# A change to a kernel

A Trainium2 kernel in raw Bass. Each change is traced through the code before it is run; then its result is given, and at the end why.

## The inputs

From the reference program:

~~~python
D_MODEL = 1024
BATCH = 1
SEQ = 512
DEPTH = 1
GRID_W = 64
CTX_LEN = 256
N_MOD = 6
DIFF_HEADS = 4
DIFF_DH = 64
DIFF_VD = 2 * DIFF_DH
ATTN_WIDTH = DIFF_HEADS * DIFF_VD
HY_WIDTH = D_MODEL - ATTN_WIDTH
HY_ORDER = 2
HY_DIRS = 2
HY_EMB_DIM = 33
HY_BANDS = (HY_EMB_DIM - 1) // 2
HY_FILTER_ORDER = 64
HY_DECAY_TARGET = 1e-2
HY_FAST_DECAY_PCT = 0.3
HY_SLOW_DECAY_PCT = 1.5
Q_COLS = DIFF_HEADS * 2 * DIFF_DH
K_COLS = Q_COLS
V_COLS = ATTN_WIDTH
HY_COLS = (HY_ORDER + 1) * HY_WIDTH
IN_COLS = Q_COLS + K_COLS + V_COLS + HY_COLS
MIX_WIDTH = ATTN_WIDTH + HY_WIDTH
D_FF = 2816
SHORT_CONV = 3
ROPE_BASE = 10000.0
QBLOCK = 128
EPS = 1e-6
F32 = jnp.float32
MEM_LEN = 256
MIX_WIDTH_2 = D_MODEL
HGRN_WIDTH = MIX_WIDTH_2 // 2
MLSTM_WIDTH = MIX_WIDTH_2 - HGRN_WIDTH
HGRN_HEADS = 4
HGRN_HEAD_DIM = HGRN_WIDTH // HGRN_HEADS
MLSTM_HEADS = 4
MLSTM_HEAD_DIM = MLSTM_WIDTH // MLSTM_HEADS
CONV_WIDTH = 5
XATTN_HEADS = 4
XATTN_HEAD_DIM = D_MODEL // XATTN_HEADS
CHUNK = 64
def setup_inputs(seed=0):
    out = dict(first_inputs(seed))
    for name, value in second_inputs(seed + 1).items():
        if name != "x":
            out[name + "_2"] = value
    return out
def setup_inputs(seed=0):
    import zlib
    import numpy as np
    out = dict(_drawn_inputs(seed))
    spreads = {}
    factors = {'norm_mix': 8.0,
     'norm_ffn': 8.0,
     'lam_q1': 8.0,
     'lam_k1': 8.0,
     'lam_q2': 3.715,
     'lam_k2': 24.747,
     'subln': 8.0,
     'hy_conv_b': 8.0,
     'hy_freq': 8.0,
     'hy_norm': 8.0,
     'ffn_conv_b': 8.0,
     'norm_xattn_2': 8.0,
     'norm_mem_2': 7.825,
     'hgrn_norm_2': 2.779,
     'mlstm_conv_b_2': 8.0,
     'mlstm_norm_2': 3.15,
     'norm_mlp_2': 6.518}
    for name, (base, spread) in spreads.items():
        noise = np.random.default_rng([zlib.crc32(name.encode()), seed]).standard_normal(out[name].shape)
        drawn = base * np.exp(spread * noise) if base else spread * noise
        out[name] = __import__('jax').numpy.asarray(drawn.astype(out[name].dtype))
    for name, factor in factors.items():
        out[name] = (out[name] * factor).astype(out[name].dtype)
    return out
~~~

## The kernel

This version passes the check below. Parts that the changes do not touch are left out, as marked.

~~~python
import math
from contextlib import ExitStack
import concourse.bass as bass
from concourse import mybir
import numpy as np
F32 = mybir.dt.float32
I32 = mybir.dt.int32
ALU = mybir.AluOpType
ACT = mybir.ActivationFunctionType
AX = mybir.AxisListType.X
P = 128
D = 1024
L = 512
CTX = 256
MEM = 256
KD = D // P
NT = L // P
HEADS = 4
DH = 64
KEYS = CTX + L
FFT = KEYS // P
HW = 512
HC = HW // P
# ... lines 24 to 41 left out
PCOL = {}
# ... lines 43 to 48 left out
NCON = 0
for _n, _w in CONSTS:
# ... lines 51 to 82 stand in the diff
            j += [f"norm_o_{(n - 3) // NT}"]
    for o in range(2):
# ... lines 85 to 92 stand in the diff
    j += ["norm_ffn"]
# ... lines 94 to 101 left out
    for n, kind in enumerate(slabs2):
# ... lines 103 to 154 left out
    return out
# ... lines 156 to 164 stand in the diff
        s += [("up", n, f"up_{4 * n + 3}") for n in range(a, a + FFH[half] // 2)]
# ... lines 166 to 170 left out
    s += [("xo", n, f"out3_{4 * n + 3}") for n in range(2)]
# ... lines 172 to 183 stand in the diff
def norm_plan():
# ... lines 185 to 205 left out
    dft_z = np.concatenate([np.cos(arg), -np.sin(arg)], axis=1).astype(f32)
    arg = turns(odd, half, 4 * L)
    idft = (np.concatenate([np.cos(arg), -np.sin(arg)]) / L).astype(f32)
    times = np.linspace(0.0, 1.0, L, dtype=f32)[taps]
    return {"dft_k": dft_k, "dft_z": dft_z, "idft_y": idft, "neg_taps": np.ascontiguousarray(-times.reshape(NT, P).T)}
def two_blocks(nc, io, out_dram):
    tables = {n: nc.inline_tensor(v, name="table_" + n).ap() for n, v in transform_tables().items()}
    jobs = job_plan()
    slabs, slab_list = slab_plan()
    norms = norm_plan()
# ... lines 216 to 218 left out
    with ExitStack() as ctx:
        def sb(name, shape, dt=F32):
            return ctx.enter_context(nc.sbuf_tensor(name, shape, dt))
        sems = {}
        def sem(name):
            if name not in sems:
                sems[name] = ctx.enter_context(nc.semaphore(name))
            return sems[name]
# ... lines 227 to 233 left out
        con = sb("consts", [P, NCON])
        ones = sb("ones", [P, P])
        masks = sb("level_masks", [P, len(LEVELS), P], mybir.dt.uint8)
        silu = sb("silu_c", [P, KD, 2])
        mod = sb("mod", [P, 48, 2])
        gain_x = sb("gain_x", [P, KD])
# ... lines 240 to 242 left out
        lam = sb("lam", [P, 4])
        stat = sb("softmax_stats", [P, 2, 16])
        refs = sb("hgrn_refs", [P, 4, 16])
# ... lines 246 to 251 stand in the diff
            return arena[:, a:a + n, :]
        def parts(name, a, n):
            return nc.alloc_sbuf_tensor_at(name, [P, n, 512], R32, offset=arena_at + 4 * 512 * a)[:]
        def tile(a):
            return arena[:, a, :]
# ... lines 257 to 262 left out
        def cc(name):
# ... lines 264 to 270 stand in the diff
        ctxT = words(8, KD * CTX).rearrange("p (k t) -> p k t", k=KD)
        Kre = [tiles(16 + 9 * o, 4) for o in range(2)]
        Kim = [tiles(20 + 9 * o, 4) for o in range(2)]
# ... lines 274 to 280 stand in the diff
        hc = words(52, KD * CTX).rearrange("p (k t) -> p k t", k=KD)
# ... lines 282 to 288 stand in the diff
        Y = tiles(70, 8)
        sin_u, sin_n = tile(70), tile(71)
        hT = [tile(72), tile(73), tile(74)]
        dec = [tile(75), tile(76)]
# ... lines 293 to 295 left out
        cos, sin = tile(82), tile(83)
# ... lines 297 to 299 left out
        lam_in = words(80, 4 * DH).rearrange("p (a d) -> p a d", a=4)
# ... lines 301 to 309 stand in the diff
        xn, xn_lo, xn_hi = tiles(48, 8), parts("xn_lo", 48, 8), parts("xn_hi", 58, 8)
# ... lines 311 to 357 left out
        rstd_ready, normed = sem("rstd_ready"), sem("normed")
        def full(eng, name):
            eng.wait_ge(psum_full, jobs[name] + 1)
            return PS[jobs[name] % 8]
        def done(eng, name):
            eng.wait_ge(psum_full, jobs[name] + 1)
        def free(ins, name):
            ins.then_inc(psum_free[jobs[name] % 8], 1)
        def evicted(eng, name):
            eng.wait_ge(psum_free[jobs[name] % 8], jobs[name] // 8 + 1)
        def conditions(s):
            return 2 if s < 4 else 1
        def loaded(eng, name):
            eng.wait_ge(sem("ld_" + name), 16)
# ... lines 372 to 377 left out
        def high(kind, n):
# ... lines 379 to 385 stand in the diff
        for name, k, n in sq_list:
# ... lines 387 to 398 left out
        def _(sp):
            def load(dst, src, name):
                sp.dma_start(dst, src).then_inc(sem("ld_" + name), 16)
# ... lines 402 to 411 left out
            def put(s, dst, src):
                h = dst.shape[1] // 2
                for a, b in ((0, h), (h, dst.shape[1])):
                    sp.dma_start(dst[:, a:b], src[:, a:b]).then_inc(w_landed[s % 2], 16)
            def slab(kind, n, w, c0):
                s = slabs[kind, n][0]
# ... lines 418 to 427 stand in the diff
            load(tiles(82, 2), io["rope"].rearrange("(a p) t -> p a t", p=P), "rope")
# ... lines 429 to 431 left out
            slab("q", 0, io["w_in"], 0)
# ... lines 433 to 447 stand in the diff
            def up_slab(s, n):
                k = k8(s).rearrange("p k (a c) -> p k a c", a=2)
                for a in range(2):
                    src = up_v[:, :, a, 256 * n:256 * n + 256] if isinstance(n, int) else up_v[:, :, a, bass.ds(256 * n, 256)]
                    sp.dma_start(k[:, :, a, :], src).then_inc(w_landed[s % 2], 16)
# ... lines 453 to 499 left out
        def _(pe):
            mm = nc.tensor.matmul
            nxt = [0]
            def open_bank(name):
                n = jobs[name]
                if n >= 8:
                    pe.wait_ge(psum_free[n % 8], n // 8)
                return PS[n % 8]
            def begin(name):
                assert jobs[name] == nxt[0], (name, jobs[name], nxt[0])
                return open_bank(name)
            def end(ins):
                ins.then_inc(psum_full, 1)
                nxt[0] += 1
            def landed(kind, n):
                s = slabs[kind, n][0]
                pe.wait_ge(w_landed[s % 2], 32 * (s // 2 + 1))
                return W[:, s % 2, :].rearrange("p (k c) -> p k c", k=KD)
# ... lines 518 to 532 left out
            def product(name, w, m, rhs, width=L, kk=KD):
                ps = begin(name)
                for k in range(kk):
                    ins = mm(ps[:, 0:width], w[:, k, P * m:P * m + P], rhs[:, k, 0:width], start=k == 0, stop=k == kk - 1)
                end(ins)
            def split_slab(kind, n):
                pe.wait_ge(w_lo, 2 * split_no[kind, n] + 2)
                s, _, end_ = slab_halves(kind, n)[1]
                k = end_ // 256 if kind == "down" else KD
                return [w[:, 0:end_].rearrange("p (k c) -> p k c", k=k) for w in (high(kind, n), W_lo[:, s, :])]
# ... lines 543 to 555 left out
            def split_product(name, w, m, op, x2, width=L, order=range(KD)):
                ps = begin(name)
                c = slice(P * m, P * m + P)
                for n, k in enumerate(order):
                    operand(op, k)
                    ins = mm3(ps[:, 0:width], w[0][:, k, c], w[1][:, k, c], x2[0][:, k, 0:width], x2[1][:, k, 0:width],
                              n == 0, n == KD - 1)
                end(ins)
# ... lines 564 to 576 left out
            def first_products(kind, op, x2, width=L, middle=None, at=KD):
                w = split_slab(kind, 0)
                hi, lo = (lambda k, m, w_=w_: w_[:, k, P * m:P * m + P] for w_ in w)
# ... lines 580 to 593 stand in the diff
            loaded(pe, "w123")
            ps = begin("h1")
            end(mm(ps[0:64, :], w123[0:33, 0:64], posT[0:33, :].rearrange("p (i e) -> p e i", e=2), start=True, stop=True))
            for n in (1, 2):
# ... lines 598 to 605 stand in the diff
                for t in range(NT):
                    for d in range(2):
# ... lines 608 to 616 stand in the diff
                for parity in range(2):
                    ps = begin(f"K{'EO'[parity]}{c}_{o}_{m}")
# ... lines 619 to 646 stand in the diff
                    rotate("q")
                ps = begin(f"v_{t}")
                op, hi, lo, a = ("hc", hc_hi, hc_lo, P * t) if t < 2 else ("hx1", hx1_hi, hx1_lo, P * (t - 2))
                for k in range(KD):
# ... lines 651 to 656 stand in the diff
                    ps = begin(f"wt_{h}_{t}_{n}")
# ... lines 658 to 661 left out
            pe.wait_ge(sem("rope_done"), 2 * HEADS)
            for m in range(HEADS):
                evicted(pe, f"kc_{m}")
            for n in range(HEADS * NT + 3):
# ... lines 666 to 671 left out
                                   kall[64 * m:64 * m + 64, h, 384 * e:384 * e + 384], start=True, stop=True))
# ... lines 673 to 686 stand in the diff
# ... lines 687 to 696 left out
            for o in range(2):
# ... lines 698 to 706 left out
                for m in range(HC):
                    for d, c in enumerate(("Zre", "Zim")):
# ... lines 709 to 712 left out
# ... lines 713 to 720 stand in the diff
# ... lines 721 to 1009 left out
        def _(act):
            A = nc.scalar.activation
            def copy(out, name, src):
                full(act, name)
                free(A(out, src, ACT.Copy), name)
            def log_exp_tables():
                act.preload_act_table_set("natural_log_exp_and_others")
            def split_w(kind, n):
                s = slabs[kind, n][0]
                act.wait_ge(w_landed[s % 2], 32 * (s // 2 + 1))
                for s_, a, b in slab_halves(kind, n):
                    A(high(kind, n)[:, a:b], W[:, s_, a:b], ACT.Copy).then_inc(w_hi, 1)
            def split_x(dst, src, bias=None):
                f = ACT.Copy if bias is None else ACT.Identity
                A(dst, src, f, **({} if bias is None else {"bias": bias})).then_inc(x_hi, 1)
            def norm_squares(name, src, width=L, before=None):
# ... lines 1026 to 1029 left out
                for k in range(n):
# ... lines 1031 to 1042 left out
                    A(dst[:, 0:width], src(k), ACT.Square).then_inc(sq_ready, 1)
            def norm_factor(name, width=L, features=D):
                first = norms[name][0]
                ps = full(act, name)
                if first:
                    act.wait_ge(normed, first)
                free(A(rstd[:, 0:width], ps[:, 0:width], ACT.Ln, scale=1.0 / features, bias=eps[:]), name)
                evicted(act, name)
                A(rstd[:, 0:width], rstd[:, 0:width], ACT.Exp, scale=-0.5).then_inc(rstd_ready, 1)
# ... lines 1052 to 1096 stand in the diff
                    if n:
                        act.wait_ge(sem("rope_done"), m + 1)
                    free(A(raw[:, m, :], ps[:], ACT.Copy), f"{c}_{m}")
            heads_out("k", 0)
            for m in range(HEADS):
# ... lines 1102 to 1113 stand in the diff
                        done(act, f"o_{h - 1}")
                    copy(wT[n][:, :, P * t:P * t + P], f"wt_{h}_{t}_{n}",
# ... lines 1116 to 1123 stand in the diff
                st = stat[:, n % 2, :]
                for m in (1, 0):
                    if m == 0 and n >= 2:
                        done(act, f"wt_{(n - 2) // NT}_{(n - 2) % NT}_1")
                    for e in range(2):
                        name = f"s_{h}_{t}_{m}_{e}"
                        ps = full(act, name)
                        A(abuf[n % 2][:, m, 384 * e:384 * e + 384], ps[:, 0:384], ACT.Exp, bias=st[:, 6 + m:7 + m],
                          scale=DH ** -0.5, accum_out=st[:, 8 + 2 * m + e:9 + 2 * m + e]).then_inc(
                              psum_free[jobs[name] % 8], 1)
            for n in range(HEADS * NT + 3):
                if n < HEADS * NT:
                    attention_exp(n)
# ... lines 1137 to 1143 stand in the diff
                        act.wait_ge(normed, norms[f"norm_o_{h - 1}"][0] + 1)
# ... lines 1145 to 1158 left out
            norm_stat("norm_hy", lambda k: u[:, k, :], features=HW, before=lambda k: act.wait_ge(sem("z_done"), HC + k + 1))
# ... lines 1160 to 1206 left out
                    gelu_tiles(half, 2, u_, None if u_ < last - 1 else ("down", 4 * half))
# ... lines 1208 to 1472 left out
        def _(dve):
# ... lines 1474 to 1481 left out
            def normalise(name, src, gain, dst, width=L, before=None):
                first, n = norms[name]
                rstd_is(name)
                for k in range(n):
                    if before:
                        before(k)
                    V.scalar_tensor_tensor(dst(k), src(k), gain(k), rstd[:, 0:width], ALU.mult, ALU.mult).then_inc(normed, 1)
            def split_w(kind, n):
                no = split_no[kind, n]
                for i, (s, a, b) in enumerate(slab_halves(kind, n)):
                    dve.wait_ge(w_hi, 2 * no + i + 1)
                    V.tensor_tensor(W_lo[:, s, a:b], W[:, s, a:b], high(kind, n)[:, a:b].bitcast(F32), ALU.subtract).then_inc(w_lo, 1)
            def split_x(name, k, lo, value, hi, shift=None):
                dve.wait_ge(x_hi, operand_no[name, k] + 1)
                if shift is None:
                    ins = V.tensor_tensor(lo, value, hi.bitcast(F32), ALU.subtract)
                else:
                    ins = V.scalar_tensor_tensor(lo, value, shift, hi.bitcast(F32), ALU.add, ALU.subtract)
                return ins.then_inc(x_lo, 1)
# ... lines 1501 to 1519 left out
            def spectrum_pair(o, c, m):
# ... lines 1521 to 1526 left out
                else:
# ... lines 1528 to 1541 stand in the diff
                    pf, pd = Psum_f[o][:, t, :], Diff_f[o][:, t, :]
                    n = 2 * (NT * o + t)
                    ps = full(dve, f_)
                    dve.wait_ge(sem("dec_ready"), n + 1)
                    V.tensor_tensor(pf, ps[:], dec[0], ALU.mult).then_inc(psum_free[jobs[f_] % 8], 1)
                    evicted(dve, f_)
                    ps = full(dve, b_)
                    dve.wait_ge(sem("dec_ready"), n + 2)
                    V.tensor_tensor(hb, ps[:], dec[1], ALU.mult).then_inc(psum_free[jobs[b_] % 8], 1)
                    evicted(dve, b_)
                    if t == 0:
                        link(V.memset(hb[0:1, :], 0.0))
# ... lines 1554 to 1606 stand in the diff
# ... lines 1607 to 1614 left out
                V.scalar_tensor_tensor(w, abuf[n % 2][:, 1, :], st[:, 14:15], w, ALU.mult, ALU.add).then_inc(sem("w_ready"), 1)
# ... lines 1616 to 1632 left out
            for n in range(HEADS * NT):
                if n + 1 < HEADS * NT:
# ... lines 1635 to 1646 stand in the diff
            for o, c, m in SPECTRA:
                evicted(dve, f"KO{c}_{o}_{m}")
            def fold(o, c):
# ... lines 1650 to 1653 left out
                V.tensor_tensor(folded[:, c, 0, :], z[:, 0:256], z[:, 511:255:-1], ALU.add).then_inc(sem("fold_done"), 1)
                V.tensor_tensor(folded[:, c, 1, :], z[:, 0:256], z[:, 511:255:-1], ALU.subtract).then_inc(sem("fold_done"), 1)
            dve.wait_ge(normed, sum(norms[f"norm_o_{HEADS - 1}"]))
            for c in range(HC):
                fold(0, c)
            for o in range(2):
                if o:
                    done(dve, "y_0_3")
                for m in range(HC):
# ... lines 1663 to 1672 left out
                    if m == HC - 1:
                        dve.wait_ge(sem("spec"), 2 * (HC * o + m + 1))
                        V.tensor_tensor(Y[:, m, :], Y[:, m, :], ta, ALU.subtract).then_inc(sem("y_last"), 1)
# ... lines 1676 to 1683 stand in the diff
                for c in range(HC):
# ... lines 1685 to 1697 left out
            normalise("norm_hy", lambda k: u[:, k, :], lambda k: pc("hy_norm", k), lambda k: mix[:, 4 + k, :])
# ... lines 1699 to 1705 stand in the diff
                free(V.scalar_tensor_tensor(x[:, m, :], ps[:], mod[:, 16 + m, 0:1], x[:, m, :], ALU.mult, ALU.add), f"out_{m}")
                if m % 4 == 0:
                    split_w(*(("out", 1) if m == 0 else ("up", 0)))
            link(V.scalar_tensor_tensor(gain_f[:], mod[:, 32:40, 0], 1.0, pc("norm_ffn", 0, 8), ALU.add, ALU.mult))
# ... lines 1710 to 1762 left out
                    gate_tiles(half, 2, u_, None if u_ < last - 1 else ("down", 4 * half))
# ... lines 1764 to 2074 left out
        def _(pool):
            G = nc.gpsimd
            G.memset(eps[:], EPS)
            G.memset(ones[:], 1.0).then_inc(sem("ones_ready"), 1)
            def load(dst, src, name):
                pool.dma_start(dst, src).then_inc(sem("ld_" + name), 16)
            def add_squares(name, width=L):
                first, n = norms[name]
                acc = tile(norm_acc[name])[:, 0:width]
                for k in range(1, n - 1):
                    i = first + k
                    pool.wait_ge(sq_ready, i + 1)
# ... lines 2087 to 2093 stand in the diff
                for m in range(HC - 1):
# ... lines 2095 to 2099 left out
                    G.tensor_tensor(Y[:, 4 + m, :], Y[:, 4 + m, :], tb, ALU.add).then_inc(sem("y_added"), 1)
# ... lines 2101 to 2161 left out
    con = np.zeros((P, NCON), f32)
# ... lines 2163 to 2187 left out
    delta = np.abs(np.linspace(fast, slow, 4 * HW, dtype=f32))
# ... lines 2189 to 2197 left out
    idft = np.concatenate([ire, iim]).astype(f32)
# ... lines 2199 to 2206 left out
        lo, hi = PCOL[name]
# ... lines 2208 to 2235 left out
    io = {n: nc.dram_tensor("in_" + n, v.shape, mybir.dt.from_np(v.dtype), kind="ExternalInput").ap() for n, v in arrays.items()}
# ... lines 2237 to 2240 left out
~~~

## The check

Each version is built for the chip and then run in the instruction-level simulator with its race detector on. The run must end, and the outputs must be finite and agree with the reference within bounds. A version can fail by a data race, a semaphore race, a deadlock, NaN or inf, wrong values, a read of memory that it has not written, or a refusal by the build. The simulator fills memory that was never written with NaN and refuses most reads of bytes that still belong to an earlier tile.

## Change 1, to the kernel above

~~~diff
--- before.py
+++ after.py
@@ -51,32 +51,39 @@
     CCOL[_n] = (NCON, NCON + _w)
     NCON += _w
 V_ORDER = list(range(FFT))
-HY_STEPS = [n for n in range(HEADS * NT) if n % NT != 2]
+HY_STEPS = {2: 4, 3: 5, 5: 6, 6: 7, 7: 8, 9: 9, 10: 10, 11: 11}
+STEP_MOD = {12: 8, 14: 9, 15: 10, 17: 11}
+SUMMED_MODS = (4, 5, 6, 7)
 XQ_STEPS = [3, 5, 8, 10]
 XO_SPLIT_0, XO_SPLIT_1 = 6, 15
 SPECTRA = [(o, c, m) for o in range(2) for c in ("re", "im") for m in range(2)]
-STEP_MOD = {6: 4, 10: 5, 14: 6, 17: 7}
-CONV_MOD = {(0, 1): 8, (0, 3): 9, (1, 1): 10, (1, 3): 11}
 def job_plan():
     j = []
-    j += ["h1", "h2", "mod_0", "h3", "mod_1", "norm_x"]
-    for o in range(2):
-        j += [f"h4_{o}_{t}_{d}" for t in range(NT) for d in range(2)] + [f"mod_{2 + o}"]
-    for o, c, m in SPECTRA:
+    j += ["h1", "h2", "mod_0", "h3"]
+    j += [f"h4_0_{t}_{d}" for t in range(NT) for d in range(2)] + ["modc_0", "mod_1"]
+    j += [f"h4_1_{t}_{d}" for t in range(NT) for d in range(2)] + ["modc_1", "norm_x"]
+    for n, (o, c, m) in enumerate(SPECTRA):
+        if n == 4:
+            j += ["mod_2", "mod_3"]
         j += [f"KE{c}_{o}_{m}", f"KO{c}_{o}_{m}"]
+        if n == 4:
+            j += ["modc_2", "modc_3"]
     j += ["norm_ctx"]
-    j += [f"k_{m}" for m in range(HEADS)] + [f"kc_{m}" for m in range(HEADS)] + [f"krot_{m}" for m in range(HEADS)]
-    j += [f"q_{m}" for m in range(HEADS)]
+    j += [f"k_{m}" for m in range(HEADS)] + [f"kc_{m}" for m in range(HEADS)]
+    j += ["q_0"] + [f"krot_{m}" for m in range(HEADS)] + ["q_1", "modc_4", "q_2", "q_3", "modc_5"]
     j += [f"v_{t}" for t in V_ORDER[:2]] + [f"qrot_{m}" for m in range(HEADS)] + [f"v_{t}" for t in V_ORDER[2:]]
+    j += ["modc_6"] + [f"hy_{m}" for m in range(HC)] + ["modc_7"]
     for n in range(HEADS * NT + 3):
         if n < HEADS * NT:
             j += [f"s_{n // NT}_{n % NT}_{m}_{e}" for m in (1, 0) for e in range(2)]
         if 2 <= n < HEADS * NT + 2:
             j += [f"wt_{(n - 2) // NT}_{(n - 2) % NT}_{e}" for e in range(2)]
         if n in HY_STEPS:
-            j += [f"hy_{HY_STEPS.index(n)}"]
+            j += [f"hy_{HY_STEPS[n]}"]
         if n in STEP_MOD:
             j += [f"mod_{STEP_MOD[n]}"]
+        if n - 1 in STEP_MOD:
+            j += [f"modc_{STEP_MOD[n - 1]}"]
         if n >= 2 and (n - 2) % NT == NT - 1:
             j += [f"o_{(n - 2) // NT}"]
         if n >= 3 and (n - 3) % NT == NT - 1:
@@ -85,8 +92,6 @@
         j += [f"zt_{o}_{t}" for t in range(NT)]
         for m in range(HC):
             j += [f"Zre_{o}_{m}", f"Zim_{o}_{m}"]
-            if (o, m) in CONV_MOD:
-                j += [f"mod_{CONV_MOD[o, m]}"]
         j += [f"y_{o}_{m}" for m in range(HC)]
     j += ["norm_hy"]
     j += [f"out_{m}" for m in range(KD)]
@@ -156,9 +161,8 @@
 def slab_plan():
     s = [(f"mod", n, f"mod_{n}") for n in range(4)]
     s += [("k", 0, "kc_3"), ("q", 0, "q_3"), ("v", 0, f"v_{V_ORDER[-1]}")]
-    for n in range(3):
-        s += [("hy", n, f"hy_{4 * n + 3}"), ("mod", 4 + n, f"mod_{4 + n}")]
-    s += [("mod", n, f"mod_{n}") for n in range(7, 12)]
+    s += [("hy", n, f"hy_{4 * n + 3}") for n in range(3)]
+    s += [("mod", n, f"mod_{n}") for n in range(8, 12)]
     s += [("out", n, f"out_{4 * n + 3}") for n in range(2)]
     for half in range(2):
         a = FFH[0] // 2 * half
@@ -172,12 +176,12 @@
     for q in range(MQ):
         s += [(kind, n, f"{kind}_{4 * n + 3}") for kind in ("mup", "mdown") for n in (2 * q, 2 * q + 1)]
     return {(k, n): (i, last) for i, (k, n, last) in enumerate(s)}, [x for x in s]
-SPLIT_KINDS = ("v", "q", "out", "up", "down", "out2", "xk", "xv", "xq", "xo", "mup", "mdown")
+SPLIT_KINDS = ("k", "v", "q", "out", "up", "down", "out2", "xk", "xv", "xq", "xo", "mup", "mdown")
 FB_SPLIT = 1
 IN2_SPLIT = 3
 def split_plan(slab_list):
     return {k: i for i, k in enumerate([(k, n) for k, n, _ in slab_list
-                                        if k in SPLIT_KINDS or (k == "in2" and n < IN2_SPLIT)])}
+                                        if k in SPLIT_KINDS or (k == "in2" and n < IN2_SPLIT) or (k, n) == ("hy", 0)])}
 def operand_plan():
     rest = [(n, k) for n in ("hx1", "hc", "mix", "ffn", "hx", "mix2", "mem", "xa", "ao", "mlp") for k in range(KD)]
     return {k: i for i, k in enumerate(rest)}
@@ -246,6 +250,7 @@
         eps = sb("eps", [P, 1])
         neg_taps = sb("neg_taps", [P, NT])
         pool_note = sb("pool_note", [P, 1])
+        mod_note = sb("mod_note", [P, 1])
         rstd = sb("rstd", [P, 512])
         PS = [ctx.enter_context(nc.psum_tensor(f"bank{b}", [P, 512], F32)) for b in range(8)]
         def tiles(a, n):
@@ -264,7 +269,7 @@
             a, b = CCOL[name]
             return con[:, a:b]
         ident = cc("ident")
-        Kdft = tiles(0, 4)
+        Kdft = tiles(12, 4)
         Zdft = words(4, 2 * 1024).rearrange("p (t f) -> p t f", t=2)
         Bdft = words(8, 8 * 256).rearrange("p (f t) -> p f t", f=8)
         folded = words(12, 4 * 512).rearrange("p (c d t) -> p c d t", c=HC, d=2)
@@ -274,7 +279,10 @@
         u = tiles(34, 12)
         Psum_f = [tiles(34, 4), tiles(42, 4)]
         Diff_f = [tiles(38, 4), tiles(52, 4)]
-        raw, rot_a, rot_b = tiles(34, 4), tiles(38, 4), tiles(42, 4)
+        raw = tiles(34, 4)
+        rot_a, rot_b = [tile(38), tile(39)], [tile(42), tile(43)]
+        mod_ring = [tile(a) for a in (40, 41, 44, 45)]
+        mod_acc = mod_row = [tile(24), tile(33)]
         w4 = words(46, 2048)
         kall = words(46, HEADS * KEYS).rearrange("p (m t) -> p m t", m=HEADS)
         qT = tiles(52, 4)
@@ -282,7 +290,7 @@
         delta = words(56, 2048)
         vall = tiles(56, 6)
         posT, w123 = tile(60), tile(61)
-        xin = tiles(62, 8)
+        xin = tiles(0, 8)
         zt = tiles(56, 4)
         mix = tiles(62, 8)
         hx1 = tiles(70, 8)
@@ -301,9 +309,9 @@
         lam_prod = words(81, 2 * DH).rearrange("p (a d) -> p a d", a=2)
         x = tiles(70, 8)
         W_hi = parts("weights_hi", 0, 16).rearrange("p (s a) c -> p s (a c)", s=2)
-        W_hi_in = {"v": parts("weights_hi_v", 0, 8).rearrange("p a c -> p (a c)"),
-                   "q": parts("weights_hi_q", 62, 8).rearrange("p a c -> p (a c)")}
-        hx1_lo, hx1_hi = parts("hx1_lo", 70, 8), parts("hx1_hi", 8, 8)
+        W_hi_in = {kind: parts("weights_hi_" + kind, a, 8).rearrange("p a c -> p (a c)")
+                   for kind, a in (("k", 62), ("q", 8), ("v", 62), ("hy", 8))}
+        hx1_lo, hx1_hi = parts("hx1_lo", 70, 8), parts("hx1_hi", 0, 8)
         hc_lo, hc_hi = (parts(n, a, 4).rearrange("p a c -> p (a c)").rearrange("p (k t) -> p k t", k=KD)
                         for n, a in (("hc_lo", 52), ("hc_hi", 78)))
         mix_lo, mix_hi = parts("mix_lo", 62, 8), parts("mix_hi", 46, 8)
@@ -379,7 +387,7 @@
             if kind in W_hi_in:
                 return W_hi_in[kind]
             return W_hi_in2[n % 2] if kind == "in2" else W_hi[:, slabs[kind, n][0] % 2, :]
-        norm_acc = {"norm_hy": 60, "norm_ffn": 80, "norm_mid": 80, "norm_mem": 83, "norm_xa": 83, "norm_mlp": 83, "norm_fin": 83}
+        norm_acc = {"norm_x": 50, "norm_ctx": 51, "norm_hy": 60, "norm_ffn": 80, "norm_mid": 80, "norm_mem": 83, "norm_xa": 83, "norm_mlp": 83, "norm_fin": 83}
         norm_names = list(norms)
         sq_list = [(name, k, n) for name, (first, n) in norms.items() for k in range(n)]
         sq_count, c_ = [], {True: 0, False: 0}
@@ -418,10 +426,10 @@
                 slot_free(s)
                 put(s, k8(s), rows(w, c0, 512))
             slab("mod", 0, io["w_mod"], 0)
+            load(w4[0:64, :], io["hy_w4"], "w4")
+            load(delta, io["delta"].partition_broadcast(P), "delta")
             load(xin, io["xT"].rearrange("(k p) t -> p k t", p=P), "x")
             slab("mod", 1, io["w_mod"], 512)
-            load(w4[0:64, :], io["hy_w4"], "w4")
-            load(delta, io["delta"].partition_broadcast(P), "delta")
             load(Kdft, tables["dft_k"].rearrange("(t p) f -> p t f", p=P), "dft_k")
             load(lam_in, io["lam"].partition_broadcast(P).rearrange("p (a d) -> p a d", a=4), "lam")
             load(ctxT, io["ctxT"].rearrange("(k p) t -> p k t", p=P), "ctx")
@@ -433,15 +441,12 @@
             slab("v", 0, io["w_in"], 1024)
             for n in range(3):
                 slab("hy", n, io["w_in"], 1536 + 512 * n)
-                if n == 0:
-                    done(sp, f"v_{V_ORDER[-1]}")
-                    load(Zdft, tables["dft_z"].rearrange("(t p) f -> p t f", p=P), "dft_z")
-                slab("mod", 4 + n, io["w_mod"], 512 * (4 + n))
-            for n in range(7, 12):
+            sp.wait_ge(sem("hx1_whole"), KD)
+            load(Zdft, tables["dft_z"].rearrange("(t p) f -> p t f", p=P), "dft_z")
+            for n in range(8, 12):
                 slab("mod", n, io["w_mod"], 512 * n)
-                if n == 7:
-                    done(sp, f"wt_{HEADS - 1}_{NT - 1}_1")
-                    load(Bdft, tables["idft_y"].rearrange("(f p) t -> p f t", p=P), "idft")
+            done(sp, f"wt_{HEADS - 1}_{NT - 1}_1")
+            load(Bdft, tables["idft_y"].rearrange("(f p) t -> p f t", p=P), "idft")
             for n in range(2):
                 slab("out", n, io["w_out"], 512 * n)
             up_v = io["ffn_w_up"].rearrange("(k p) (a c) -> p k a c", p=P, a=2)
@@ -580,14 +585,25 @@
                 together([open_bank(f"{kind}_{m}") for m in range(4)], hi, lo, x2,
                          lambda k: pe.wait_ge(x_hi, operand_no[op, k] + 1), lambda k: operand(op, k), end, middle, at, width)
             def modulation(s):
-                n = conditions(s)
                 if s == 0:
                     pe.wait_ge(sem("silu_ready"), 1)
                 w = landed("mod", s)
                 ps = begin(f"mod_{s}")
-                for m in range(4):
-                    for k in range(KD):
-                        ins = mm(ps[:, 2 * m:2 * m + n], w[:, k, P * m:P * m + P], silu[:, k, 0:n], start=k == 0, stop=k == KD - 1)
+                for k in range(KD):
+                    ins = mm(ps[0:2, :], silu[:, k, :], w[:, k, :], start=k == 0, stop=k == KD - 1)
+                end(ins)
+            def modulation_columns(s):
+                ps = begin(f"modc_{s}")
+                if s in SUMMED_MODS:
+                    pe.wait_ge(sem("mod_summed"), s - SUMMED_MODS[0] + 1)
+                    for m in range(4):
+                        ins = mm(ps[:, 2 * m:2 * m + 1], mod_acc[s % 2][:, P * m:P * m + P], ones[:, 0:1], start=True, stop=True)
+                else:
+                    if s == 0:
+                        loaded(pe, "con")
+                    evicted(pe, f"mod_{s}")
+                    for m in range(4):
+                        ins = nc.tensor.transpose(ps[:, 2 * m:2 * m + 2], mod_row[s % 2][0:2, P * m:P * m + P], ident[0:2, 0:2])
                 end(ins)
             pe.wait_ge(sem("ones_ready"), 1)
             loaded(pe, "pos")
@@ -598,8 +614,8 @@
                 pe.wait_ge(sem("sin_done"), n)
                 ps = begin(f"h{n + 1}")
                 end(mm(ps[0:64, :], w123[0:64, 64 * n:64 * n + 64], hT[n - 1][0:64, :], start=True, stop=True))
-                modulation(n - 1)
-            norm_sum("norm_x")
+                if n == 1:
+                    modulation(0)
             pe.wait_ge(sem("sin_done"), 3)
             loaded(pe, "w4")
             for o in range(2):
@@ -608,9 +624,15 @@
                         ps = begin(f"h4_{o}_{t}_{d}")
                         end(mm(ps[:], hT[2][0:64, P * t:P * t + P], w4[0:64, 512 * (2 * o + d):512 * (2 * o + d) + 512],
                                start=True, stop=True))
-                modulation(2 + o)
+                modulation_columns(o)
+                if o == 0:
+                    modulation(1)
+            norm_sum("norm_x")
             loaded(pe, "dft_k")
-            for o, c, m in SPECTRA:
+            for n, (o, c, m) in enumerate(SPECTRA):
+                if n == 4:
+                    modulation(2)
+                    modulation(3)
                 pe.wait_ge(sem("filter_ready"), NT * (o + 1))
                 src = (Psum_f if c == "re" else Diff_f)[o]
                 f0 = (256 if c == "im" else 0) + P * m
@@ -619,28 +641,26 @@
                     for t in range(2):
                         ins = mm(ps[:], Kdft[:, 2 * parity + t, f0:f0 + P], src[:, 2 * parity + t, :], start=t == 0, stop=t == 1)
                     end(ins)
+                if n == 4:
+                    modulation_columns(2)
+                    modulation_columns(3)
             norm_sum("norm_ctx", CTX)
-            w = landed("k", 0)
-            loaded(pe, "con")
-            banks = [open_bank(f"k_{m}") for m in range(HEADS)]
-            for k in range(KD):
-                pe.wait_ge(sem("shifted"), k + 1)
-                for m, ps in enumerate(banks):
-                    ins = mm(ps[:], w[:, k, P * m:P * m + P], hx1[:, k, :], start=k == 0, stop=k == KD - 1)
-                    if k == KD - 1:
-                        end(ins)
-            pe.wait_ge(sem("shifted"), 2 * KD)
+            first_products("k", "hx1", (hx1_hi, hx1_lo))
+            w = split_slab("k", 0)
             for m in range(HEADS):
-                product(f"kc_{m}", w, m, hc, CTX)
+                split_product(f"kc_{m}", w, m, "hc", (hc_hi, hc_lo), CTX)
             def rotate(c):
                 for m in range(HEADS):
                     evicted(pe, f"{c}_{m}")
                     ps = begin(f"{c}rot_{m}")
                     end(mm(ps[:], cc("swap"), raw[:, m, :], start=True, stop=True))
-            rotate("k")
             w = split_slab("q", 0)
             for m in range(HEADS):
                 split_product(f"q_{m}", w, m, "hx1", (hx1_hi, hx1_lo))
+                if m == 0:
+                    rotate("k")
+                elif m % 2:
+                    modulation_columns(4 + m // 2)
             w = split_slab("v", 0)
             for n, t in enumerate(V_ORDER):
                 if n == 2:
@@ -651,6 +671,11 @@
                     operand(op, k)
                     ins = mm3(ps[:], hi[:, k, a:a + P], lo[:, k, a:a + P], w[0][:, k, :], w[1][:, k, :], k == 0, k == KD - 1)
                 end(ins)
+            modulation_columns(6)
+            w = split_slab("hy", 0)
+            for m in range(HC):
+                split_product(f"hy_{m}", w, m, "hx1", (hx1_hi, hx1_lo))
+            modulation_columns(7)
             def weights_T(h, t):
                 pe.wait_ge(sem("w_ready"), NT * h + t + 1)
                 for n in range(2):
@@ -673,14 +698,16 @@
                 if 2 <= n < HEADS * NT + 2:
                     weights_T(*divmod(n - 2, NT))
                 if n in HY_STEPS:
-                    m = HY_STEPS.index(n)
-                    if m == 0:
+                    m = HY_STEPS[n]
+                    if m == HC:
                         pe.wait_ge(sem("hx1_whole"), KD)
                     if m % 4 == 0:
                         w_hy = landed("hy", m // 4)
                     product(f"hy_{m}", w_hy, m % 4, hx1)
                 if n in STEP_MOD:
                     modulation(STEP_MOD[n])
+                if n - 1 in STEP_MOD:
+                    modulation_columns(STEP_MOD[n - 1])
                 if n >= 2 and (n - 2) % NT == NT - 1:
                     h = (n - 2) // NT
                     for t in range(NT):
@@ -713,8 +740,6 @@
                         for t in range(2):
                             ins = mm(ps[:], Zdft[:, t, f0:f0 + P], zt[:, 2 * d + t, :], start=t == 0, stop=t == 1)
                         end(ins)
-                    if (o, m) in CONV_MOD:
-                        modulation(CONV_MOD[o, m])
                 loaded(pe, "idft")
                 for c in range(HC):
                     ps = begin(f"y_{o}_{c}")
@@ -1052,45 +1077,59 @@
             def norm_stat(name, src, width=L, features=D, before=None):
                 norm_squares(name, src, width, before)
                 norm_factor(name, width, features)
-            def shift(name, chunk, which, dst):
-                first, n = norms[name]
-                for k in range(KD):
-                    act.wait_ge(normed, first + k + 1)
-                    A(dst(k), dst(k), ACT.Identity, bias=mod[:, 8 * chunk + k, which:which + 1]).then_inc(sem("shifted"), 1)
             loaded(act, "par")
             act.wait_ge(sem("ones_ready"), 1)
             A(silu[:].rearrange("p k c -> p (k c)"), pc("cc", 0, 16), ACT.Silu).then_inc(sem("silu_ready"), 1)
             for n in range(3):
-                if n == 2:
-                    loaded(act, "x")
-                    norm_squares("norm_x", lambda k: xin[:, k, :])
                 act.wait_ge(sem("sin_arg"), n + 1)
                 A(hT[n][0:64, :], sin_u[0:64, :], ACT.Sin).then_inc(sem("sin_done"), 1)
+            def mod_rows_out(s):
+                if s in (2, 3, 8, 9):
+                    done(act, f"modc_{s - 2}")
+                copy(mod_row[s % 2][0:2, :], f"mod_{s}", PS[jobs[f"mod_{s}"] % 8][0:2, :])
             log_exp_tables()
-            norm_factor("norm_x")
+            mod_rows_out(0)
             loaded(act, "delta")
             loaded(act, "neg_taps")
-            for i in range(16):
-                o, t, d = i // 8, i // 2 % 4, i % 2
-                if i >= 2:
-                    evicted(act, f"h4_{(i - 2) // 8}_{(i - 2) // 2 % 4}_{d}")
-                A(dec[i % 2], delta[:, 512 * (2 * o + d):512 * (2 * o + d) + 512], ACT.Exp,
-                  scale=neg_taps[:, t:t + 1]).then_inc(sem("dec_ready"), 1)
-            for o, c, m in SPECTRA:
+            def decays(o):
+                for i in range(8 * o, 8 * o + 8):
+                    t, d = i // 2 % 4, i % 2
+                    if i >= 2:
+                        evicted(act, f"h4_{(i - 2) // 8}_{(i - 2) // 2 % 4}_{d}")
+                    A(dec[i % 2], delta[:, 512 * (2 * o + d):512 * (2 * o + d) + 512], ACT.Exp,
+                      scale=neg_taps[:, t:t + 1]).then_inc(sem("dec_ready"), 1)
+            def spectrum_out(o, c, m):
                 dst = (Kre if c == "re" else Kim)[o]
                 copy(dst[:, m, :], f"KE{c}_{o}_{m}", PS[jobs[f"KE{c}_{o}_{m}"] % 8][:])
-            act.wait_ge(sem("lam_sum"), 1)
-            A(lam[:, 0:2], lam[:, 0:2], ACT.Exp).then_inc(sem("lam_exp"), 1)
+            decays(0)
+            loaded(act, "x")
+            norm_squares("norm_x", lambda k: xin[:, k, :])
+            mod_rows_out(1)
+            decays(1)
+            norm_factor("norm_x")
             loaded(act, "ctx")
             norm_squares("norm_ctx", lambda k: ctxT[:, k, :], CTX)
-            shift("norm_x", 0, 0, lambda k: hx1[:, k, :])
+            for n, (o, c, m) in enumerate(SPECTRA[:5]):
+                if n == 4:
+                    mod_rows_out(2)
+                    act.wait_ge(sem("lam_sum"), 1)
+                    A(lam[:, 0:2], lam[:, 0:2], ACT.Exp).then_inc(sem("lam_exp"), 1)
+                    mod_rows_out(3)
+                spectrum_out(o, c, m)
+            split_w("k", 0)
+            for n, (o, c, m) in enumerate(SPECTRA[5:]):
+                spectrum_out(o, c, m)
+                for k in range(2 * n, 2 * n + 2):
+                    act.wait_ge(normed, norms["norm_x"][0] + k + 1)
+                    split_x(hx1_hi[:, k, :], hx1[:, k, :], mod[:, k, 0:1])
+            for k in range(6, KD):
+                act.wait_ge(normed, norms["norm_x"][0] + k + 1)
+                split_x(hx1_hi[:, k, :], hx1[:, k, :], mod[:, k, 0:1])
             norm_factor("norm_ctx", CTX)
-            shift("norm_ctx", 0, 1, lambda k: hc[:, k, :])
+            for k in range(KD):
+                act.wait_ge(normed, norms["norm_ctx"][0] + k + 1)
+                split_x(hc_hi[:, k, :], hc[:, k, :], mod[:, k, 1:2])
             split_w("q", 0)
-            for n, (hi, whole) in enumerate(((hx1_hi, hx1), (hc_hi, hc))):
-                for k in range(KD):
-                    act.wait_ge(sem("shifted"), KD * n + k + 1)
-                    split_x(hi[:, k, :], whole[:, k, :])
             def heads_out(c, n):
                 for m in range(HEADS):
                     ps = full(act, f"{c}_{m}")
@@ -1102,12 +1141,15 @@
                 copy(kall[:, m, 0:CTX], f"kc_{m}", PS[jobs[f"kc_{m}"] % 8][:, 0:CTX])
             split_w("v", 0)
             heads_out("q", 1)
+            split_w("hy", 0)
             for t in V_ORDER:
                 copy(vall[:, t, :], f"v_{t}", PS[jobs[f"v_{t}"] % 8][:])
             act.wait_ge(sem("rope_done"), 2 * HEADS)
             def hyena_mid(m):
                 ps = full(act, f"hy_{m}")
                 A(u[:, m, :], ps[:], ACT.Identity, scale=pc("hy_conv_w", 12 + m), bias=pc("hy_conv_b", m)).then_inc(sem("hy_mid"), 1)
+            for m in range(HC):
+                hyena_mid(m)
             def weights_out(h, t):
                 for n in range(2):
                     if h:
@@ -1116,8 +1158,6 @@
                          PS[jobs[f"wt_{h}_{t}_{n}"] % 8][:, 0:384].rearrange("p (j t) -> p j t", j=3))
             def attention_exp(n):
                 h, t = divmod(n, NT)
-                if n == 0:
-                    act.wait_ge(sem("hx1_whole"), KD)
                 act.wait_ge(sem("smax"), n + 1)
                 if n >= 2:
                     act.wait_ge(sem("w_ready"), n - 1)
@@ -1137,7 +1177,9 @@
                 if 2 <= n < HEADS * NT + 2:
                     weights_out(*divmod(n - 2, NT))
                 if n in HY_STEPS:
-                    hyena_mid(HY_STEPS.index(n))
+                    hyena_mid(HY_STEPS[n])
+                if n in STEP_MOD:
+                    mod_rows_out(STEP_MOD[n])
                 if n >= 3 and (n - 3) % NT == NT - 1:
                     h = (n - 3) // NT
                     if h:
@@ -1528,14 +1570,29 @@
                     V.tensor_tensor(k[:, 2 + m, :], ps[:], k[:, m, :], ALU.subtract)
                 free(V.tensor_tensor(k[:, m, :], k[:, m, :], ps[:], ALU.add), name)
             def mod_column(s):
-                ps = full(dve, f"mod_{s}")
-                n = conditions(s)
+                ps = full(dve, f"modc_{s}")
+                n = 2 if s < 4 else 1
                 b = pc("b_mod", 4 * s, 4).unsqueeze(2).to_broadcast([P, 4, n])
-                free(V.tensor_tensor(mod[:, 4 * s:4 * s + 4, 0:n], ps[:, 0:8].rearrange("p (m c) -> p m c", c=2)[:, :, 0:n], b, ALU.add), f"mod_{s}")
+                free(V.tensor_tensor(mod[:, 4 * s:4 * s + 4, 0:n], ps[:, 0:8].rearrange("p (m c) -> p m c", c=2)[:, :, 0:n], b, ALU.add), f"modc_{s}")
+            def mod_products(s, rows_):
+                acc = mod_acc[s % 2]
+                for k in rows_:
+                    i = KD * (s - SUMMED_MODS[0]) + k
+                    dve.wait_ge(sem(f"ld_mod_row{i % 4}"), 16 * (i // 4 + 1))
+                    row = mod_ring[i % 4]
+                    g = silu[:, k, 0:1]
+                    if k == 0:
+                        done(dve, f"modc_{s - 2}")
+                        V.tensor_scalar(acc, row, g, None, ALU.mult).then_inc(sem("mod_added"), 1)
+                    else:
+                        dve.wait_ge(sem("mod_added"), i)
+                        ins = V.scalar_tensor_tensor(acc, row, g, acc, ALU.mult, ALU.add)
+                        ins.then_inc(sem("mod_added"), 1)
+                    if k == KD - 1:
+                        dve.wait_ge(sem("mod_added"), i + 1)
+                        V.tensor_copy(mod_note[:], eps[:]).then_inc(sem("mod_summed"), 1)
             for n in range(3):
                 sine_argument(n)
-                if n:
-                    mod_column(n - 1)
             for o in range(2):
                 for t in range(NT):
                     f_, b_ = f"h4_{o}_{t}_0", f"h4_{o}_{t}_1"
@@ -1554,53 +1611,68 @@
                     link(V.tensor_tensor(pd, pf, hb, ALU.subtract))
                     V.tensor_tensor(pf, pf, hb, ALU.add).then_inc(sem("filter_ready"), 1)
                     dve.wait_ge(sem("filter_ready"), NT * o + t + 1)
-                mod_column(2 + o)
+                mod_column(o)
             loaded(dve, "lam")
             link(V.tensor_tensor(lam_prod, lam_in[:, 0:4:2, :], lam_in[:, 1:4:2, :], ALU.mult))
             V.tensor_reduce(lam[:, 0:2], lam_prod, AX, ALU.add).then_inc(sem("lam_sum"), 1)
+            dve.wait_ge(sem("silu_ready"), 1)
+            for pair in SPECTRA[:5]:
+                spectrum_pair(*pair)
+            for n in (2, 3):
+                mod_column(n)
             for n in range(4):
-                evicted(dve, f"mod_{n}")
+                evicted(dve, f"modc_{n}")
             link(V.scalar_tensor_tensor(gain_x[:], mod[:, 8:16, 0], 1.0, pc("norm_mix", 0, 8), ALU.add, ALU.mult))
             link(V.scalar_tensor_tensor(gain_c[:], mod[:, 8:16, 1], 1.0, pc("norm_mix", 0, 8), ALU.add, ALU.mult))
-            for pair in SPECTRA[:4]:
+            normalise("norm_x", lambda k: xin[:, k, :], lambda k: gain_x[:, k:k + 1], lambda k: hx1[:, k, :])
+            for pair in SPECTRA[5:]:
                 spectrum_pair(*pair)
-            normalise("norm_x", lambda k: xin[:, k, :], lambda k: gain_x[:, k:k + 1], lambda k: hx1[:, k, :])
-            for pair in SPECTRA[4:]:
-                spectrum_pair(*pair)
-            done(dve, "KOim_1_1")
+            split_w("k", 0)
+            for k in range(KD):
+                split_x("hx1", k, hx1_lo[:, k, :], hx1[:, k, :], hx1_hi[:, k, :], mod[:, k, 0:1])
             normalise("norm_ctx", lambda k: ctxT[:, k, :], lambda k: gain_c[:, k:k + 1], lambda k: hc[:, k, :], CTX)
+            for k in range(KD):
+                split_x("hc", k, hc_lo[:, k, :], hc[:, k, :], hc_hi[:, k, :], mod[:, k, 1:2])
             dve.wait_ge(sem("lam_exp"), 1)
             link(V.tensor_tensor(lam[:, 3:4], lam[:, 1:2], lam[:, 0:1], ALU.subtract))
             link(V.tensor_scalar(lam[:, 2:3], lam[:, 3:4], -LAM_INIT, None, ALU.add))
             link(V.tensor_scalar(subln[:], pc("subln"), 1.0 - LAM_INIT, None, ALU.mult))
             loaded(dve, "rope")
             split_w("q", 0)
-            done(dve, f"k_{HEADS - 1}")
-            for k in range(KD):
-                split_x("hx1", k, hx1_lo[:, k, :], hx1[:, k, :], hx1_hi[:, k, :])
             def rope(c, dst, n):
                 for m in range(HEADS):
                     evicted(dve, f"{c}_{m}")
-                    V.tensor_tensor(rot_a[:, m, :], raw[:, m, :], cos, ALU.mult).then_inc(sem("rope_a"), 1)
+                    a_, b_ = rot_a[m % 2], rot_b[m % 2]
+                    if m >= 2:
+                        dve.wait_ge(sem("rope_done"), n + m - 1)
+                    V.tensor_tensor(a_, raw[:, m, :], cos, ALU.mult).then_inc(sem("rope_a"), 1)
                     ps = full(dve, f"{c}rot_{m}")
-                    free(V.tensor_tensor(rot_b[:, m, :], ps[:], sin, ALU.mult), f"{c}rot_{m}")
+                    free(V.tensor_tensor(b_, ps[:], sin, ALU.mult), f"{c}rot_{m}")
                     dve.wait_ge(sem("rope_a"), n + m + 1)
                     evicted(dve, f"{c}rot_{m}")
-                    V.tensor_tensor(dst(m), rot_a[:, m, :], rot_b[:, m, :], ALU.add).then_inc(sem("rope_done"), 1)
+                    V.tensor_tensor(dst(m), a_, b_, ALU.add).then_inc(sem("rope_done"), 1)
+            mod_products(4, range(KD))
             rope("k", lambda m: kall[:, m, CTX:KEYS], 0)
-            done(dve, f"kc_{HEADS - 1}")
-            for k in range(KD):
-                split_x("hc", k, hc_lo[:, k, :], hc[:, k, :], hc_hi[:, k, :])
+            mod_products(5, range(KD))
             split_w("v", 0)
+            mod_column(4)
+            mod_products(6, range(KD))
             dve.wait_ge(sem("rope_done"), HEADS)
             done(dve, "v_1")
+            mod_column(5)
             rope("q", lambda m: qT[:, m, :], HEADS)
+            split_w("hy", 0)
+            mod_products(7, range(KD))
+            mod_column(6)
             def hyena_taps(m):
                 dve.wait_ge(sem("hy_mid"), m + 1)
                 ps = full(dve, f"hy_{m}")
                 w = [pc("hy_conv_w", 12 * i + m) for i in (0, 2)]
                 link(V.scalar_tensor_tensor(u[:, m, 1:L], ps[:, 0:L - 1], w[0], u[:, m, 1:L], ALU.mult, ALU.add))
                 free(V.scalar_tensor_tensor(u[:, m, 0:L - 1], ps[:, 1:L], w[1], u[:, m, 0:L - 1], ALU.mult, ALU.add), f"hy_{m}")
+            for m in range(HC):
+                hyena_taps(m)
+            mod_column(7)
             def combine(h, t):
                 n = NT * h + t
                 st = stat[:, n % 2, :]
@@ -1635,12 +1707,12 @@
                     score_max(n + 1)
                 combine(*divmod(n, NT))
                 if n in HY_STEPS:
-                    hyena_taps(HY_STEPS.index(n))
-                if n in STEP_MOD:
-                    mod_column(STEP_MOD[n])
+                    hyena_taps(HY_STEPS[n])
+                if n - 1 in STEP_MOD:
+                    mod_column(STEP_MOD[n - 1])
                 if n >= NT and n % NT == 2:
                     head_norm(n // NT - 1)
-            mod_column(7)
+            mod_column(11)
             head_norm(HEADS - 1)
             for m in range(3 * HC):
                 evicted(dve, f"hy_{m}")
@@ -1676,8 +1748,6 @@
                         evicted(dve, re)
                         evicted(dve, im)
                         V.tensor_tensor(Y[:, 4 + m, :], Y[:, 4 + m, :], tb, ALU.add).then_inc(sem("y_last"), 1)
-                    if (o, m) in CONV_MOD:
-                        mod_column(CONV_MOD[o, m])
                 if o == 0:
                     for h in range(HEADS):
                         head_split(h)
@@ -1699,7 +1769,7 @@
             for k in range(4, KD):
                 head_split(k)
             for s in range(4, 12):
-                evicted(dve, f"mod_{s}")
+                evicted(dve, f"modc_{s}")
             loaded(dve, "x2")
             for m in range(KD):
                 ps = full(dve, f"out_{m}")
@@ -2087,7 +2157,16 @@
                     if k > 1:
                         pool.wait_ge(sq_added, sq_count[i] - 1)
                     G.tensor_tensor(acc, acc, sq[i % 2][:, 0:width], ALU.add).then_inc(sq_added, 1)
-            done(pool, f"v_{V_ORDER[-1]}")
+            add_squares("norm_x")
+            add_squares("norm_ctx", CTX)
+            done(pool, "KOim_1_1")
+            for i in range(KD * len(SUMMED_MODS)):
+                s, k = divmod(i, KD)
+                s += SUMMED_MODS[0]
+                if i >= 4:
+                    pool.wait_ge(sem("mod_added"), i - 3)
+                pool.dma_start(mod_ring[i % 4], io["w_mod"][P * k:P * k + P, 512 * s:512 * s + 512]).then_inc(sem(f"ld_mod_row{i % 4}"), 16)
+            done(pool, "hy_3")
             for k in range(KD):
                 G.tensor_tensor(hx1[:, k, :], hx1_lo[:, k, :].bitcast(F32), hx1_hi[:, k, :].bitcast(F32), ALU.add).then_inc(sem("hx1_whole"), 1)
             def spectrum_sums(o):
~~~

### Trace

1. Hunks in order.
- Plan constants: `HY_STEPS` becomes a dict, `STEP_MOD = {12: 8, 14: 9, 15: 10, 17: 11}`, and `CONV_MOD` goes. `job_plan` gains `modc_*` jobs, hence new PSUM bank numbers.
- Slabs: mod 4 to 7 leave the W ring. "k" and ("hy", 0) become split slabs.
- Tiles: `Kdft` moves to 12, `xin` to 0, `hx1_hi` to 0. `mod_ring` takes 40, 41, 44, 45; `mod_acc`/`mod_row` take 24, 33; `rot_a` and `rot_b` have two tiles each; `W_hi_in` gets four entries; `norm_acc` gains 50 and 51.
- SP: loads are reordered, and `Zdft` waits on `hx1_whole`.
- PE: row-form modulation, `modulation_columns`, split k and hy_0..3.
- ACT: `mod_rows_out`, `decays`, shifts folded into `split_x`; the `shifted` and n==0 `hx1_whole` waits go.
- DVE: `mod_products`, `mod_column` on `modc_*`, reordered calls.
- Pool: norm adds, 32 row DMAs, `hx1` rebuild after `hy_3`.

2. Tiles 24 and 33. `Kre` holds 16..19 and 25..28, `Kim` holds 20..23 and 29..32, so both are spare. Is each row overwritten too early? `mod_rows_out(2)` waits `modc_0`. `mod_products(4)` does `done(dve, f"modc_{s - 2}")`, i.e. modc_2. For s=10 no explicit wait exists, but `full` on `mod_10` passes only after `modc_8`, which precedes it in the in-order PE job count. Closed.

3. Row ring. Pool row i>=4 waits `mod_added` i-3, so row i-4 has been consumed. Row 0, 4, ... wait 16, 32, ... on `ld_mod_row0`, with one DMA in flight per semaphore. Row 31 waits 28 and DVE waits 16*8=128. Tiles 40, 41, 44, 45 held `Diff_f[0]` and `Psum_f[1]`; `done(pool, "KOim_1_1")` ends those reads. `u[:, 6]` is tile 40, written after `hy_6`, which follows `modc_7` and therefore `mod_summed` 4. Closed.

4. Accumulation. k=1 waits `mod_added` 1 before reading `acc`, which covers the same-engine read-after-write that the Trainium skill's page "VectorE: DVE Perf Modes" warns of. `mod_summed` rises only after `mod_added` i+1. `silu` is covered by DVE's added `silu_ready` wait. Closed.

5. Operands. The row matmul has silu [128,2] stationary and w [128,512] moving, with `ps[0:2, :]` 512 fp32, one bank. The transposes take [2,128] with a 2x2 identity to [128,2] fp32. The sum uses `ones[:, 0:1]`, giving one column. All write PSUM from TensorE and are legal in shape.

6. Split operands. `hx1_hi[k]` overwrites `xin[k]` only after `normed` first+k+1. W_hi: k at 62; q at 8..15 after all `norm_ctx` normalises, hence after `ctxT` and `Kdft` reads; v over k after the `kc_3` copy; hy over q after `heads_out("q", 1)`. Split order on ACT and DVE is k, q, v, hy, equal to the slab list. PE's removed `shifted` waits are replaced by `x_hi`/`x_lo`. The place of `abuf` and `W_lo` is in left-out lines, so the removed n==0 wait cannot be fully judged.

7. Early waits. Jobs: mod_0=2, h4_0 = 4..11, modc_0=12, mod_1=13, h4_1 = 14..21, modc_1=22, norm_x=23. ACT does rows 0, decays(0), squares, rows 1, decays(1); PE does modc_0, mod_1, h4_1, modc_1. Does `mod_1` wait on something ACT issues later? Its bank 5 needs job 5, freed by DVE after `dec` 1 to 2. No cycle. The line loading "con" is left out.

8. Middle. k=45..48, kc=49..52, q_0=53, krot=54..57, q_1=58, modc_4=59, q_2, q_3 = 60, 61, modc_5=62. DVE finishes `mod_products(4)` before `rope("k")`. PE's `modc_5` needs krot_0 freed and `mod_summed` 2, and both come from DVE work that needs nothing later than krot. qrot_2=67 needs modc_4 freed, done by `mod_column(4)` before `rope("q")`. No cycle. The two-tile rope waits `rope_done` n+m-1: q, m=2 waits 5, which means m=0 is done. Closed.

9. Attention steps. PE loops n over `range(HEADS * NT + 3)` = 0..18. It does `modulation` at 12, 14, 15, 17 and, through `if n - 1 in STEP_MOD`, `modulation_columns` at 13 (8), 15 (9), 16 (10), 18 (11). This agrees with `job_plan`. ACT loops over the same 19 values, so rows 8..11 all go out.

10. Does DVE evict all four? Its loop is `for n in range(HEADS * NT):`, n=0..15. `if n - 1 in STEP_MOD: mod_column(STEP_MOD[n - 1])` fires at n=13 for 8 and at n=15 for 9. Slab 10 needs n=16, which the loop never reaches. After the loop stands only `mod_column(11)`. The old `CONV_MOD` call that handled slab 10 is removed, and no other printed call covers it: `mod_column(o)`, (2, 3), 4, 5, 6, 7 and 11 are the rest. Thus `mod_column(10)` never runs.

11. Consequence. `modc_10` fills a bank at job J, and the only `free` for it is inside `mod_column`. Following jobs: J+1, J+2 = wt_3_3_0 and wt_3_3_1; J+3 = mod_11; J+4 = o_3; J+5 = modc_11; J+6 = norm_o_3; J+7 = zt_0_0; J+8 = zt_0_1. `open_bank` for J+8 waits `psum_free[J % 8]` at (J+8)//8, and the count stays one short. PE halts at `zt_0_1`. DVE then waits for transforms that PE never issues, and ACT and SP wait behind them. Even without that, `evicted(dve, "modc_10")` in `for s in range(4, 12)` could not hold, and `mod[:, 40:44]` would stay unwritten.

12. Could another engine supply the missing increment? `mod_rows_out` frees `mod_10`, a different job, and each bank's counter gets one increment per job. No printed line makes it up.

13. Weighing. The missing eviction is certain on every schedule and stops PE before the unwritten `mod` columns would be read. Placement of `abuf` stays unseen and is only possible trouble. The forecast is a hang at the first reuse of the bank of `modc_10`.

Verdict before the run: it deadlocks (chance of passing: 3 in 100).

### Result

The version deadlocked.

~~~text
DeadlockException: Deadlock detected!
simulate(): machine quiescent with 22 timeline(s) still parked — deadlock:
  core 0 I-11735: parked on SemWait { wait: SyncWait { sync_type: semaphore, id: 198, ant_name: Some("spec"), wait_mode: sem_ge_imm, wait_value: Some(2), wait_reg: None }, receive_overhead_ns: 35 }
  core 0 I-147: parked on SemWait { wait: SyncWait { sync_type: semaphore, id: 100, ant_name: Some("psum_full"), wait_mode: sem_ge_imm, wait_value: Some(236), wait_reg: None }, receive_overhead_ns: 0 }
  core 0 I-1690: parked on SemWait { wait: SyncWait { sync_type: semaphore, id: 101, ant_name: Some("psum_free0"), wait_mode: sem_ge_imm, wait_value: Some(25), wait_reg: None }, receive_overhead_ns: 12 }
  core 0 I-7051: parked on SemWait { wait: SyncWait { sync_type: semaphore, id: 100, ant_name: Some("psum_full"), wait_mode: sem_ge_imm, wait_value: Some(200), wait_reg: None }, receive_overhead_ns: 8 }
[cut]
~~~

## Trying a fix

Step 10 found it. With `modc_10` as job 192, the parked wait `psum_free0` >= 25 is `open_bank` for job 200, `zt_0_1`. The wait `psum_full` >= 236 matches `out_3`, job 235. The message is cut. DVE must evict `modc_10` between the columns of 9 and 11.

~~~diff
--- before.py
+++ after.py
@@ -1713,4 +1713,5 @@
                 if n >= NT and n % NT == 2:
                     head_norm(n // NT - 1)
+            mod_column(10)
             mod_column(11)
             head_norm(HEADS - 1)
~~~

The added call supplies the missing increment on bank 0 and writes `mod[:, 40:44]`. `modc_10` needs only row 10 from ACT and `wt_3_2_*`, all independent of later DVE work, so no cycle arises. All twelve `modc_*` jobs then have one eviction. The convolution and everything after it have not run yet: moved tiles, left-out waits, or a race there could still show. That leaves a moderate risk. Chance of passing: 77 in 100.

The patched version passed the check.

The run confirms that the added call closes the deadlock and that nothing behind it fails the check; the patched version was not run on a chip. The patch cures the fault and gives up nothing of the change. "DVE must evict `modc_10` between the columns of 9 and 11" is too strict: after `mod_column(11)` would also do, since `modc_11` and `norm_o_3` precede `zt_0_1`. "needs only row 10 from ACT" omits the bank's previous job, 184, which ACT frees.

## Why change 1 failed

The rule is the code's `open_bank` count: every job needs one `free` on its bank before the bank's next job can start. Before the change, DVE tested `CONV_MOD` over the same steps as PE, and slab 7, which PE reached at step 17, had its own `mod_column(7)` after DVE's shorter loop. A chip would be expected to hang too: the Trainium skill's page "Debugging Trainium Hangs" lists unsatisfiable semaphore waits as a cause (not run).

The trace in hindsight. The forecast was right. Step 10 decided it, and step 11's offsets agree with the recount.

One aside in step 11 is false: without the PE halt, `evicted(dve, "modc_10")` "could not hold". That wait is for a count on bank 0, which the free of a later bank 0 job would also supply.

That PE stops at `zt_0_1` agrees with the message. Step 11's claim about what DVE waits for rested on left-out lines. Step 6's doubt over the removed n == 0 wait is not borne out in the simulator: the patched version leaves that wait out and passed there; a chip was not run.

To carry over. When work is moved into a software-pipelined loop, check that the loop of each engine that must act on that work reaches every step at which the work falls due, or that the engine handles the remainder after its loop, so that each PSUM job gets its one eviction.
